# A change to a kernel

A Trainium2 kernel in raw Bass. Each change is traced through the code before it is run; then its result is given, and at the end why.

## The inputs

From the reference program:

~~~python
D_MODEL = 1024
BATCH = 1
SEQ = 512
DEPTH = 1
D_PLE = 256
HEAD_DIM = 64
ROPE_DIM = HEAD_DIM // 4
ROPE_THETA = 500000.0
N_HEADS_A = 8
N_HEADS_B = 8
WIDTH_A = N_HEADS_A * HEAD_DIM
WIDTH_B = N_HEADS_B * HEAD_DIM
N_IDX_HEADS = 8
IDX_DIM = 64
TOPK_MAX = 256
Q_BLOCK = 128
EPS = 1e-6
NEG = -1e30
SPLITS = (WIDTH_A, HEAD_DIM, HEAD_DIM, WIDTH_A,
          N_IDX_HEADS * IDX_DIM, IDX_DIM, N_IDX_HEADS,
          WIDTH_B, WIDTH_B, WIDTH_B, N_HEADS_B, WIDTH_B)
D_IN = sum(SPLITS)
ROPE_THETA_2 = 10000.0
BLOCK = 128
SWA_HEADS = 8
SWA_KV_HEADS = 2
SWA_GROUP = SWA_HEADS // SWA_KV_HEADS
WINDOW = 128
MLA_HEADS = 8
MLA_NOPE_DIM = 64
MLA_ROPE_DIM = 32
MLA_V_DIM = 64
MLA_QK_DIM = MLA_NOPE_DIM + MLA_ROPE_DIM
Q_LORA_RANK = 384
KV_LORA_RANK = 256
D_FF = -(-8 * D_MODEL // (3 * 256)) * 256
IN_WIDTH = int(sum(IN_SIZES))
IN_OFFSETS = [int(v) for v in np.cumsum(IN_SIZES)[:-1]]
_drawn_inputs = setup_inputs
def setup_inputs(seed=0):
    out = dict(first_inputs(seed))
    for name, value in second_inputs(seed + 1).items():
        if name != "x":
            out[name + "_2"] = value
    return out
def setup_inputs(seed=0):
    import zlib
    import numpy as np
    out = dict(_drawn_inputs(seed))
    spreads = {}
    factors = {'g_post': 4.427,
     'g_ple': 4.707,
     'mix_norm_g_2': 8.0,
     'swa_sinks_2': 182.463,
     'q_norm_g_2': 8.0,
     'kv_norm_g_2': 8.0,
     'ffn_norm_g_2': 5.708,
     'final_norm_g_2': 23.931}
    for name, (base, spread) in spreads.items():
        noise = np.random.default_rng([zlib.crc32(name.encode()), seed]).standard_normal(out[name].shape)
        drawn = base * np.exp(spread * noise) if base else spread * noise
        out[name] = __import__('jax').numpy.asarray(drawn.astype(out[name].dtype))
    for name, factor in factors.items():
        out[name] = (out[name] * factor).astype(out[name].dtype)
    return out
~~~

## The kernel

This version passes the check below. Parts that the changes do not touch are left out, as marked.

~~~python
from contextlib import ExitStack
import numpy as np
import concourse.bass as bass
from concourse import mybir
F32 = mybir.dt.float32
F32R = mybir.dt.float32r
BF16 = mybir.dt.bfloat16
ALU = mybir.AluOpType
ACT = mybir.ActivationFunctionType
P = 128
S = 512
NB = S // P
D = 1024
KD = D // P
DH = 64
# ... lines 16 to 24 left out
DFF = 2816
CH = 2048
# ... lines 27 to 62 left out
    for n, half, freqs in (
        ("1", 8, f(500000.0) ** (-np.arange(8, dtype=f) / f(8))),
        ("2", 32, f(10000.0) ** (-np.arange(0, 64, 2, dtype=f) / f(64))),
        ("3", 16, f(10000.0) ** (-np.arange(0, 32, 2, dtype=f) / f(32))),
    ):
# ... lines 68 to 71 left out
def halves_apart():
    head, half, f = np.meshgrid(np.arange(H), np.arange(2), np.arange(DH // 2), indexing="ij")
    at = S // 2 * (head // 4) + P * half + DH // 2 * (head % 4) + f
# ... lines 75 to 82 left out
def plan_weights():
    chunks, units = [], {}
    def unit(name, rows, per, pieces, heads=1):
        first, n = len(chunks), heads * sum(w for _, _, w in pieces)
        sizes = per if isinstance(per, list) else [per] * (rows // P // per)
        k = 0
        for size in sizes:
            off, ps = 0, []
            for arr, col, w in pieces:
                ps.append((arr, k * P, col, w, off, heads))
                off += w
            assert size * n <= CH
            chunks.append((size, n, ps, k))
            k += size
        units[name] = (first, len(sizes), rows // P, n)
# ... lines 98 to 126 left out
    for i in range(2, 4):
        unit(f"n{i}", D, 4, [(w2, O2_GA + 512 * i, 512)])
    for i in range(2):
        for n, arr in (("za", "w_o_swa_2"), ("zb", "w_o_mla_2")):
            unit(f"{n}{i}", WA, 4, [(arr, 512 * i, 512)])
    for i in range(2):
# ... lines 133 to 139 stand in the diff
          UNITS["kvl"][0], UNITS["kvl"][0] + 1, UNITS["ukv"][0]]
LAST_OF = {f + n - 1: name for name, (f, n, _, _) in UNITS.items()}
# ... lines 142 to 157 left out
def side_steps(unit, groups):
    first, n, _, _ = UNITS[unit]
# ... lines 160 to 163 left out
SIDE_FIRST = {"fox": 8, "dsa": 8, "swa": 10, "mla": 8}
# ... lines 165 to 168 left out
def side_count(name, i):
    first = SIDE_FIRST[name]
    done = first + min(SIDE_ALL - first, max(0, i - SIDE_FROM + 1))
    return done + sum(per * max(0, i - start + 1) for start, per in SIDE_TAIL[name])
def side_end(name, tile):
    step = 12 + 4 * (tile % 2) + 16 * (tile // 2)
    return next(i for i in range(NU + 9) if side_count(name, i) >= step)
PAIR_HI_AT, PAIR_LO_AT = {6: 2, 14: 3}, {6: 2, 14: 3}
# ... lines 177 to 182 stand in the diff
    use = {}
    def fill(stage, banks):
        use[stage] = []
        for b in banks:
            use[stage].append((b, count[b]))
            count[b] += 1
# ... lines 189 to 214 left out
    fill("norm2", [6, 7]); fill("pg0", four); fill("pg1", four)
    fill("norm3", [6, 7])
    fill("sq", four); fill("norm4", [6, 7]); fill("skv", four)
    fill("ql", four); fill("kvl", four)
    fill("t.sk", [4, 5, 6, 7])
    fill("t.cq", [4, 5, 6]); fill("t.ck", [7, 3])
    attention("swa")
    fill("t.kr", [6]); fill("uqn", four); fill("uqr", [4, 5, 6, 7])
    fill("ukn", four); fill("t.mq", [0, 1]); fill("ukv", [4, 5, 6, 7])
    attention("mla")
# ... lines 225 to 233 stand in the diff
    ctx = ExitStack()
    with ctx:
        def sb(name, shape, dt=F32):
            return ctx.enter_context(nc.sbuf_tensor(name, shape, dt))
        def sem(name):
            return ctx.enter_context(nc.semaphore(name))
        def place(name, offset, shape, dt=F32):
            with ExitStack() as st:
                if offset:
                    st.enter_context(nc.sbuf_tensor("below_" + name, [P, int(offset * 256)], F32))
                return st.enter_context(nc.sbuf_tensor(name, shape, dt))
        rT = sb("rT", [P, NB])
        ident = sb("ident", [P, P])
# ... lines 247 to 258 left out
        qs = sb("qs", [P, 2, H])
        lf_parts = sb("lf_parts", [P, 2, NB * H], F32R)
        sb("pad", [P, 40])
        w_raw = sb("w_raw", [P, 2, CH])
        w_hi = sb("w_hi", [P, 2, CH], F32R)
        w_lo = sb("w_lo", [P, 2, CH], F32R)
        aH = sb("aH", [P, KD, S], F32R)
        aL = sb("aL", [P, KD, S], F32R)
        rB = sb("rB", [P, S])
        ssum = sb("ssum", [P, S])
        sq = sb("sq", [P, 2, S])
        cst = place("cst", 106.5, [P, CST_W - P])
        cum_table = place("cum_table", 127, [P, S], F32R)
        xT = place("xT", 0, [P, KD, S])
# ... lines 273 to 333 left out
        gates2 = ([sgN0[:, j, :] for j in range(NB)] + [sgN1[:, j, :] for j in range(NB)]
                  + [sq[:, 0, :], sq[:, 1, :], ssum[:], sgN2[:]] + [sgN3[:, j, :] for j in range(NB)])
        uH2, uL2 = place("uH2", 40, [P, KD, S], F32R), place("uL2", 56, [P, KD, S], F32R)
# ... lines 337 to 347 stand in the diff
            return cst[:, o - P:o - P + w]
        def rope_tab(name, half):
# ... lines 350 to 354 left out
        w_hi_ready, w_lo_ready, w_used = sem("w_hi_ready"), sem("w_lo_ready"), sem("w_used")
# ... lines 356 to 380 left out
        p_hi_ready, p_lo_ready = sem("p_hi_ready"), sem("p_lo_ready")
        x_new, y_ready = sem("x_new"), sem("y_ready")
# ... lines 383 to 389 stand in the diff
        dve_step, act_step = sem("dve_step"), sem("act_step")
        first_half_hi = sem("first_half_hi")
        last_gate, last_y, last_square = sem("last_gate"), sem("last_y"), sem("last_square")
        rows_moved = sem("rows_moved")
# ... lines 394 to 399 stand in the diff
            return (qbT, kbT)[part][:, j, :].bitcast(F32R)
        def att_done(name):
            b, n = USE[name + ".o"][H - 1]
            return emptied[b], n + 1
        def wait_filled(eng, stage, i):
            b, n = USE[stage][i]
            eng.wait_ge(filled[b], n + 1)
        def wait_emptied(eng, stage, i):
            b, n = USE[stage][i]
            eng.wait_ge(emptied[b], n + 1)
        def bank_of(stage, i):
            return bank[USE[stage][i][0]]
        def empties(ins, stage, i):
            ins.then_inc(emptied[USE[stage][i][0]], 1)
        def wait_used(eng, c):
            if c in LAST_OF:
                wait_filled(eng, LAST_OF[c], len(USE[LAST_OF[c]]) - 1)
            else:
                eng.wait_ge(w_used, sum(1 for i in range(c + 1) if i not in LAST_OF))
# ... lines 419 to 425 left out
        def p_views(a, i, pt, part):
            h, b = a.units[i]
            at = [p_place(a, h, kb, b) for kb in p_order(a, h, b)]
# ... lines 429 to 438 left out
        def qi_ready(eng, part_, k):
            steps_ready, chunks_ready = ((qi_hi, w_hi_ready), (qi_lo, w_lo_ready))[part_]
            if k % 4 == 3:
                eng.wait_ge(chunks_ready, k // 4 + 1)
            else:
                eng.wait_ge(steps_ready, 3 * (k // 4) + k % 4 + 1)
        def qi_done(ins, part_, k):
            steps_ready, chunks_ready = ((qi_hi, w_hi_ready), (qi_lo, w_lo_ready))[part_]
            ins.then_inc(chunks_ready if k % 4 == 3 else steps_ready, 1)
        def summed(n, j):
            return 8 * (n - 1) + j - (1 if n > 3 or j == 8 and n == 3 else 0)
# ... lines 450 to 455 stand in the diff
            landed.append(total[c % 2])
        block = ctx.enter_context(nc.Block())
        @block.sync
        def _(sp_):
            sp_.dma_start(gv[:], dram["gains"]).then_inc(gains_landed, 16)
            xv = dram["xT"].rearrange("(k p) t -> p k t", p=P)
            def load(c):
                if c >= 2:
                    sp_.wait_ge(w_hi_ready, c - 1)
                    sp_.wait_ge(w_lo_ready, c - 1)
                per, n, ps, _ = CHUNKS[c]
                v = w_view(w_raw, c)
                for arr, r0, c0, w, off, heads in ps:
# ... lines 469 to 475 left out
                    sp_.dma_start(v[:, :, off:off + w], src).then_inc(w_landed[c % 2], 16)
            def load_cum(h):
                sp_.dma_start(cB[:, h % 2, :], cum_dram[h:h + 1, :].broadcast_to([P, S])).then_inc(cum_landed[h % 2], 16)
            def stack_head(h):
                sp_.wait_ge(pair_hi_ready, 2 * (h // 2) + 2)
                sp_.wait_ge(pair_lo_ready, 2 * (h // 2) + 2)
                r = slice(DH * (h % 2), DH * (h % 2) + DH)
                hi, lo = ([f(p, h // 2)[r, :] for p in range(2)] for f in (pair_hi, pair_lo))
# ... lines 484 to 487 left out
            arr, _, c0, w, _, _ = CHUNKS[0][2][0]
# ... lines 489 to 497 left out
            for c in range(2, len(CHUNKS)):
# ... lines 499 to 502 left out
                if c == UNITS["vb"][0]:
                    wait_emptied(sp_, "cum", 0)
                    sp_.dma_start(cum_dram, cT[:, :]).then_inc(cum_stored, 16)
                    sp_.wait_ge(cum_stored, 16)
# ... lines 507 to 511 left out
                if c == UNITS["qa"][0]:
                    for h in range(2, H):
                        wait_emptied(sp_, "fox.l", NB * (h - 1) - 1)
                        load_cum(h)
                        stack_head(h)
                if c == UNITS["wo0"][0] + 1:
                    sp_.wait_ge(u_lo_ready, 16)
                    sp_.dma_start(xT[:], xv).then_inc(x_back, 16)
                if c == UNITS["ya0"][0]:
                    sp_.wait_ge(u_lo_ready, 8)
                    sp_.dma_start(pr[:], dram["pT"].rearrange("(k p) t -> p k t", p=P)).then_inc(p_landed, 16)
                if c == UNITS["skv"][0]:
                    sp_.wait_ge(x_new, 16)
                    sp_.dma_start(x_dram, xT[:].rearrange("p k t -> p (k t)")).then_inc(x_stored, 16)
                    wait_filled(sp_, "wo1", NB - 1)
                    sp_.dma_start(rot[:].rearrange("p c t -> p (c t)"), dram["rot"]).then_inc(rot_landed, 16)
# ... lines 528 to 540 stand in the diff
        def _(pool):
            pool.memset(ones[:], 1.0).then_inc(ones_ready, 1)
            next_chunk = [2]
            pool.wait_ge(w_lo_ready, 2)
            def lo_through(c_end):
                for c in range(next_chunk[0], min(c_end + 1, len(CHUNKS))):
                    n = CHUNKS[c][0] * CHUNKS[c][1]
                    if c == UNITS["pg0"][0] + 1:
                        pool.wait_ge(x_new, 5)
                    if c == UNITS["sq"][0] + 1:
                        pool.wait_ge(w_landed[c % 2], landed[c])
                        wait_used(pool, c - 2)
                        for q in range(2):
                            at = slice(q * n // 4, (q + 1) * n // 4)
# ... lines 555 to 558 left out
                    if c in BY_DVE:
                        pool.wait_ge(w_lo_ready, c + 1)
                        next_chunk[0] = c + 1
                        continue
                    pool.wait_ge(w_hi_ready, c + 1)
                    pool.tensor_tensor(out=w_lo[:, c % 2, 0:n], in0=w_raw[:, c % 2, 0:n],
                                       in1=w_hi[:, c % 2, 0:n].bitcast(F32), op=ALU.subtract).then_inc(w_lo_ready, 1)
# ... lines 566 to 572 left out
            def lo_quarter(c, q):
                n = CHUNKS[c][0] * CHUNKS[c][1] // 4
                at = slice(q * n, q * n + n)
                if q == 0:
                    pool.wait_ge(w_hi_ready, c + 1)
                ins = pool.tensor_tensor(out=w_lo[:, c % 2, at], in0=w_raw[:, c % 2, at],
# ... lines 579 to 628 left out
        def _(act):
            nxt = [2]
            def hi_through(c_end):
                for c in range(nxt[0], min(c_end + 1, len(CHUNKS))):
                    n = CHUNKS[c][0] * CHUNKS[c][1]
                    act.wait_ge(w_landed[c % 2], landed[c])
                    if c >= 2:
                        wait_used(act, c - 2)
                    act.activation(w_hi[:, c % 2, 0:n], w_raw[:, c % 2, 0:n], ACT.Copy).then_inc(w_hi_ready, 1)
                    nxt[0] = c + 1
            def ahead(unit):
                first, n, _, _ = UNITS[unit]
                hi_through(first + n)
            def evac(stage, i, dst, src=None, scale=1.0):
                wait_filled(act, stage, i)
                src = bank_of(stage, i)[:] if src is None else src
                empties(act.activation(dst, src, ACT.Copy, scale=scale), stage, i)
# ... lines 646 to 665 left out
            def silu(g, j):
                wait_emptied(act, ("ga", "gb")[g], j)
                t = (gA, gB)[g][:, j, :]
                act.activation(t, t, ACT.Silu).then_inc(gate_ready, 1)
# ... lines 670 to 954 left out
            for i in range(8):
                o = (oA, oB)[i // 4]
                act.wait_ge(*att_done("swa" if i < 4 else "mla"))
                act.activation(uH2[:, i, :], o[:, i % 4, :], ACT.Copy).then_inc(u_hi_ready, 1)
                if i == 3:
                    ahead("za0")
            for q in range(8, 16):
                gate_sigmoid(2, q)
            ahead("zb0")
            sums_high(8, yA2, z_hi, "zb1", "wp0")
            for j in range(KD):
                if j % 4 == 0:
                    ahead(f"wp{j // 4}")
                wait_emptied(act, f"wp{j // 4}", j % 4)
                act.activation(aH[:, j, :], xT[:, j, :], ACT.Copy, scale=gv[:, GV["ffn"] + j:GV["ffn"] + j + 1]).then_inc(a_hi_ready, 1)
# ... lines 970 to 997 stand in the diff
            steps, ropes = [0], [0]
            def link(ins):
                steps[0] += 1
                ins.then_inc(dve_step, 1)
                dve.wait_ge(dve_step, steps[0])
            def once_low(dst, hi, src):
                splits[0] += 1
                dve.wait_ge(split_hi, splits[0])
                dve.tensor_tensor(out=dst, in0=src, in1=hi.bitcast(F32), op=ALU.subtract).then_inc(split_lo, 1)
            def mult(o, a, b):
                return dve.tensor_tensor(out=o, in0=a, in1=b, op=ALU.mult)
            def add_sq(n, j):
                dve.wait_ge(sq_ready, 8 * (n - 1) + j + 1)
                if j == 0:
                    if n > 1:
                        wait_filled(dve, f"norm{n - 1}", 0)
                    dve.tensor_copy(ssum[:], sq[:, 0, :]).then_inc(sum_ready, 1)
                else:
                    dve.wait_ge(sum_ready, summed(n, j))
                    dve.tensor_tensor(out=ssum[:], in0=ssum[:], in1=sq[:, j % 2, :], op=ALU.add).then_inc(sum_ready, 1)
# ... lines 1018 to 1054 left out
            def evac(stage, i, dst, src=None):
                wait_filled(dve, stage, i)
                empties(dve.tensor_copy(dst, bank_of(stage, i)[:] if src is None else src), stage, i)
# ... lines 1058 to 1115 left out
            def low_half(c, q):
# ... lines 1117 to 1123 left out
                ins = dve.tensor_tensor(out=w_lo[:, c % 2, at], in0=w_raw[:, c % 2, at],
# ... lines 1125 to 1272 left out
                    gate_tile("m1", i - 5, gates1[NB + i - 5])
# ... lines 1274 to 1290 left out
            def residual(n, gname, after, gnext):
                for j in range(9):
                    if j < 8:
                        g = gv[:, GV[gname] + j:GV[gname] + j + 1]
                        rows = bank_of("norm3", 1)[:] if n == 2 else rB[:]
                        ins = dve.scalar_tensor_tensor(out=tmp[:, j % 2, :], in0=oT[:, j, :], scalar=g, in1=rows,
# ... lines 1297 to 1427 left out
            for i in range(8):
# ... lines 1429 to 1432 left out
                dve.tensor_tensor(out=uL2[:, i, :], in0=o[:, i % 4, :], in1=uH2[:, i, :].bitcast(F32),
                                  op=ALU.subtract).then_inc(u_lo_ready, 1)
            blend(8, ("za", "zb"), yA2, yB2, z_hi, z_lo, gates2)
            dve.wait_ge(x_back, 32)
            for j in range(9):
                if j < 8:
                    wait_filled(dve, f"wp{j // 4}", j % 4)
                    empties(dve.tensor_tensor(out=xT[:, j, :], in0=bank_of(f"wp{j // 4}", j % 4)[:], in1=xT[:, j, :],
                                              op=ALU.add), f"wp{j // 4}", j % 4)
                if j >= 1:
# ... lines 1443 to 1477 stand in the diff
                b, n = USE[stage][i]
                if n:
                    pe.wait_ge(emptied[b], n)
                return bank[b]
            def fills(ins, stage, i):
                ins.then_inc(filled[USE[stage][i][0]], 1)
            def gemm(unit, in_hi, in_lo, token_major, in_ready=None, between=None, k_first=0, by_rows=False):
                first, n_chunks, _, _ = UNITS[unit]
                for c in range(first, first + n_chunks):
                    if c != first + n_chunks - 1 or by_rows:
                        for k in range(CHUNKS[c][0]):
                            if between and CHUNKS[c][3] + k == UNITS[unit][2] - 1:
                                between()
                            last = CHUNKS[c][3] + k == UNITS[unit][2] - 1
# ... lines 1492 to 1497 left out
            def part(unit, c, j, in_hi, in_lo, token_major, in_ready, k_first, k0, k1, turn=(ROUNDED, REST)):
                first, n_chunks, total, n = UNITS[unit]
                if k0 == 0 and j == 0 and ROUNDED in turn:
                    pe.wait_ge(w_hi_ready, c + 1)
# ... lines 1502 to 1505 left out
                wh, wl = w_view(w_hi, c), w_view(w_lo, c)
                for k in range(k0, k1):
                    kk = CHUNKS[c][3] + k
# ... lines 1509 to 1514 left out
                    if token_major:
                        tok = slice(j * P, (j + 1) * P)
                        o = out_b[:, 0:n]
                        pairs = {ROUNDED: ((ah[:, tok], wh[:, k, :]), (ah[:, tok], wl[:, k, :])), REST: ((al[:, tok], wh[:, k, :]),)}
                    else:
                        col = slice(j * P, (j + 1) * P)
# ... lines 1521 to 1533 left out
            def norm(n, busy=0):
# ... lines 1535 to 1540 left out
                if n == 3:
                    keep_busy(open_bank("sq", 0), 1)
                    for b in range(NB):
                        if b % 2 == 0:
                            pe.wait_ge(*((last_square, 1), (sq_ready, 24))[b // 2])
                        ins = pe.matmul(o[:, b:b + 1], sq[:, 1, b * P:(b + 1) * P], ones[:, 0:1], start=False, stop=True,
                                        skip_group_check=True)
# ... lines 1548 to 1563 left out
            def attention(name, scores, values, sc_, pt, v_stage=None):
                a = ATT[name]
                for i in range(NU + LAG_PV + 1):
                    if i < NU:
# ... lines 1568 to 1577 left out
                        if name == "fox":
                            ins = pe.matmul(o[:, b * P:(b + 1) * P], ident16[:], diag16[:], start=False, stop=True,
                                            skip_group_check=True)
# ... lines 1581 to 1694 left out
            for jb in range(NB):
                later = cum_table[:, 0:S - jb * P]
# ... lines 1697 to 1706 left out
            first = UNITS["gb"][0]
# ... lines 1708 to 1771 left out
            first = UNITS["ukv"][0]
# ... lines 1773 to 1782 left out
                      lambda h, kb: mvS[:, kb, h, :, :], sc2, pT2, "ukv")
            for n, u in enumerate(("za0", "zb0", "za1", "zb1")):
                gemm(u, uH2, uL2, False, u_from(None, 16 + 4 * (n % 2)), k_first=4 * (n % 2))
            for n in range(2):
                gemm(f"wp{n}", z_hi, z_lo, False, u_from(None, 24))
            first = UNITS["f0"][0]
            for k in range(CHUNKS[first][0]):
                for j in range(NB):
                    part("f0", first, j, aH, aL, False, a_ready(3), 0, k, k + 1)
            norm(5)
            for j in range(NB):
# ... lines 1794 to 1826 stand in the diff
def kernel(**inputs):
    import concourse.bacc as bacc
# ... lines 1829 to 1833 left out
    arrays["final_norm_g_2"] = np.ascontiguousarray(np.asarray(inputs["final_norm_g_2"]).reshape(1, D))
    arrays["xT"] = np.ascontiguousarray(np.asarray(inputs["x"])[0].T)
# ... lines 1836 to 1840 left out
    dram = {n: nc.dram_tensor(f"in_{n}", a.shape, mybir.dt.from_np(a.dtype), kind="ExternalInput").ap()
# ... lines 1842 to 1846 left out
~~~

## The check

Each version is built for the chip and then run in the instruction-level simulator with its race detector on. The run must end, and the outputs must be finite and agree with the reference within bounds. A version can fail by a data race, a semaphore race, a deadlock, NaN or inf, wrong values, a read of memory that it has not written, or a refusal by the build. The simulator fills memory that was never written with NaN and refuses most reads of bytes that still belong to an earlier tile.

## Change 1, to the kernel above

~~~diff
--- before.py
+++ after.py
@@ -133,7 +133,6 @@
         unit(f"wp{i}", D, 4, [("w_out_2", 512 * i, 512)])
     for i in range(DFF // 256):
         unit(f"f{i}", D, 4, [("w_gate_2", 256 * i, 256), ("w_up_2", 256 * i, 256)])
-    unit("down", DFF, 2, [("w_down_2", 0, D)])
     return chunks, units
 CHUNKS, UNITS = plan_weights()
 BY_DVE = [UNITS["ga"][0] + 1, UNITS["gb"][0] + 1, UNITS["pg0"][0], UNITS["sq"][0] + 1, UNITS["skv"][0],
@@ -177,6 +176,10 @@
 ROUNDS_KA, ROUNDS_PAIR, ROUNDS_VB, ROUNDS_NEXT = 2, 7, 1, 1
 PT_W = NB * (NB + 1)
 RING = 5
+PAIRS, EARLY, HT = DFF // 256, 9, S // 2
+STEPS = 2 * PAIRS
+FIRST_FOUR = (("p1", 1, 0), ("p6", 3, 3), ("p5", 2, 1), ("p4", 0, 2))
+LAST_THREE = {"p2": (2, 2), "p7": (1, 1), "p3": (0, 3)}
 LAG_R, LAG_T, LAG_HI, LAG_LO, LAG_PV = 2, 4, 4, 5, 8
 def plan_banks():
     count = [0] * 8
@@ -225,9 +228,12 @@
     for i, n in enumerate(("za0", "zb0", "za1", "zb1", "wp0", "wp1")):
         fill(n, ([0, 3, 6, 7], [1, 2, 4, 5])[i % 2])
     fill("f0", four); fill("norm5", [6, 7])
+    fill("xt", [4, 5, 6, 7] * 2)
     for i in range(1, DFF // 256):
         fill(f"f{i}", four)
-    fill("down", list(range(8)))
+    for product, banks in (("p1", (4, 5)), ("p6", (6, 7)), ("p5", (0, 1)), ("p4", (2, 3)),
+                           ("p2", (4, 5)), ("p7", (6, 7)), ("p3", (0, 1))):
+        fill(product, banks)
     return use
 USE = plan_banks()
 def build(nc, dram, out):
@@ -337,11 +343,17 @@
         yA2, yB2 = place("yA2", 72, [P, KD, S]), place("yB2", 88, [P, 2, S])
         zH2, zL2 = place("zH2", 92, [P, NB, S], F32R), place("zL2", 100, [P, NB, S], F32R)
         z_hi, z_lo = ([t[:, j, :] for t in pair for j in range(NB)] for pair in ((zH2, uH2), (zL2, uL2)))
-        NF = DFF // P
-        fH, fL = place("fH", 16, [P, NF, S], F32R), place("fL", 60, [P, NF, S], F32R)
-        fg, fu = place("fg", 104, [P, 2, S]), place("fu", 108, [P, 2, S])
-        gfin = place("gfin", 104, [P, D])
-        xr = xT[:, :, :].rearrange("p a b -> p (a b)").rearrange("p (b d) -> p b d", b=NB)
+        fg, fu = place("fg", 121, [P, 2, S]), place("fu", 125, [P, 2, S])
+        first_hi, first_lo = ([place(f"first_{n}{j}", 16 + 8 * j + at, [P, 4, HT], F32R) for j in range(EARLY)]
+                              for n, at in (("hi", 0), ("lo", 4)))
+        later = [place(f"later{i}", 4 * i, [P, 4, HT]) for i in range(PAIRS - EARLY)]
+        last_raw = place("last_raw", 88, [P, PAIRS, 3, HT])
+        x_turned, xr = place("x_turned", 72, [P, NB, D]), place("xr", 32, [P, NB, D])
+        m1, gfin = place("m1", 48, [P, 2, S]), place("gfin", 52, [P, D])
+        third_raw, t3 = place("third_raw", 8, [P, CH]), place("t3", 4, [P, S])
+        last_hi, last_lo = ([a[:, 4:7, :].rearrange("p k t -> p (k t)").rearrange("p (r q t) -> p r q t", r=2, q=3)[:, r] for r in range(2)]
+                            + [place(f"last_{n}{r}", 56 + 6 * (r - 2) + at, [P, 3, HT], F32R)[:] for r in (2, 3)]
+                            for n, a, at in (("hi", aH, 0), ("lo", aL, 3)))
         oT, eT = yB, yA
         def tab(name):
             o, w = _C[name]
@@ -383,7 +395,13 @@
         ql_sq, ql_r, ql_scaled = sem("ql_sq"), sem("ql_r"), sem("ql_scaled")
         c_hi_ready, c_lo_ready = sem("c_hi_ready"), sem("c_lo_ready")
         kr_split, q_roped = sem("kr_split"), sem("q_roped")
-        ff_act, ff_prod, ff_hi, ff_lo = sem("ff_act"), sem("ff_prod"), sem("ff_hi"), sem("ff_lo")
+        ff_act, ff_done = sem("ff_act"), sem("ff_done")
+        first_split_hi, first_split_lo = sem("first_split_hi"), sem("first_split_lo")
+        last_split_hi, last_split_lo = sem("last_split_hi"), sem("last_split_lo")
+        down_landed = [sem(f"down_landed{i}") for i in range(3)]
+        down_summed, down_hi, down_lo, down_used = sem("down_summed"), sem("down_hi"), sem("down_lo"), sem("down_used")
+        pre_landed, pre_summed, pre_stored = sem("pre_landed"), sem("pre_summed"), sem("pre_stored")
+        tok_stored, tok_back, fin_sum = sem("tok_stored"), sem("tok_back"), sem("fin_sum")
         fin_ready, fin_sq, fin_rms, stored = sem("fin_ready"), sem("fin_sq"), sem("fin_rms"), sem("stored")
         fin_bias, fin_inv = sem("fin_bias"), sem("fin_inv")
         half_scaled = [sem(f"half_scaled{i}") for i in range(2)]
@@ -394,6 +412,8 @@
         rot_landed, q_hi_moved, q_lo_moved = sem("rot_landed"), sem("q_hi_moved"), sem("q_lo_moved")
         x_dram = nc.dram_tensor("x_scratch", (P, KD * S), F32, kind="Internal").ap()
         cum_dram = nc.dram_tensor("cum_scratch", (H, S), F32, kind="Internal").ap()
+        tok_dram = nc.dram_tensor("tok_scratch", (P, NB * D), F32, kind="Internal").ap()
+        sums_dram = nc.dram_tensor("sums_scratch", (PAIRS - 1, P, 2 * D), F32, kind="Internal").ap()
         def pair_hi(part, j):
             return ((tQ, tK), (oddQ, oddK))[j % 2][part][:, :].bitcast(F32R)
         def pair_lo(part, j):
@@ -450,6 +470,27 @@
         def w_view(buf, c):
             per, n, _, _ = CHUNKS[c]
             return buf[:, c % 2, 0:per * n].rearrange("p (k n) -> p k n", n=n)
+        n_chunks = len(CHUNKS)
+        def down_raw(d):
+            return third_raw[:, :] if d % 3 == 0 else w_raw[:, (n_chunks + d % 3 - 1) % 2, :]
+        def down_part(part_, d):
+            if d % 3 == 2:
+                return (aH, aL)[part_][:, 0:4, :].rearrange("p k t -> p (k t)")
+            return (w_hi, w_lo)[part_][:, (n_chunks + d % 3) % 2, :]
+        def down_landed_by(d):
+            return sum(16 if i == PAIRS - 1 else 32 for i in range(d % 3, d + 1, 3))
+        def down_done(eng, n):
+            if n == PAIRS:
+                wait_filled(eng, "p4", 1)
+            else:
+                eng.wait_ge(down_used, n if n < PAIRS else n - 1)
+        def pair_of(d):
+            k = 2 * (d % PAIRS)
+            return dram["w_down_2"][0, k * P:(k + 2) * P, :].rearrange("(k p) n -> p k n", p=P)
+        def first_slot(j):
+            return j if j < EARLY else j - EARLY
+        def first_raw(j):
+            return later[0] if j < EARLY else later[j - EARLY]
         landed, total = [], [0, 0]
         for c, (per, _, ps, _) in enumerate(CHUNKS):
             total[c % 2] += sum(16 * (per if heads > 1 else 1) for _, _, _, _, _, heads in ps) if c >= 2 else 0
@@ -528,13 +569,40 @@
                 if c == UNITS["za0"][0]:
                     wait_emptied(sp_, "mla.o", H - 1)
                     sp_.dma_start(xT[:].rearrange("p k t -> p (k t)"), x_dram).then_inc(x_back, 16)
-                if c == UNITS["down"][0] + 4:
-                    sp_.wait_ge(ff_lo, NF)
+                if c == UNITS["f3"][0]:
+                    for i in range(8):
+                        wait_emptied(sp_, "xt", i)
+                    sp_.dma_start(tok_dram, x_turned[:].rearrange("p b d -> p (b d)")).then_inc(tok_stored, 16)
+            for d in range(STEPS):
+                if d == 0:
+                    sp_.wait_ge(pre_stored, 32 * (PAIRS - 1))
+                elif d < 3:
+                    sp_.wait_ge(w_hi_ready, n_chunks - 2 + d)
+                    sp_.wait_ge(w_lo_ready, n_chunks - 2 + d)
+                else:
+                    sp_.wait_ge(down_lo, d - 2)
+                raw, j = down_raw(d), d % PAIRS
+                if d == PAIRS - 1:
+                    sp_.dma_start(raw.rearrange("p (k n) -> p k n", n=D), pair_of(d)).then_inc(down_landed[d % 3], 16)
+                elif d < PAIRS:
+                    sp_.dma_start(raw[:, 0:S], pair_of(d)[:, 0, 0:S]).then_inc(down_landed[d % 3], 16)
+                    sp_.dma_start(raw[:, S:CH], sums_dram[j, :, S:CH]).then_inc(down_landed[d % 3], 16)
+                else:
+                    first = sums_dram[j, :, 0:S] if j < PAIRS - 1 else pair_of(d)[:, 0, S:D]
+                    sp_.dma_start(raw[:, S:D], first).then_inc(down_landed[d % 3], 16)
+                    sp_.dma_start(raw[:, D:CH], pair_of(d)[:, 1, :]).then_inc(down_landed[d % 3], 16)
+                if d == 7:
+                    sp_.wait_ge(tok_stored, 16)
+                    sp_.wait_ge(down_used, 4)
+                    sp_.dma_start(xr[:].rearrange("p b d -> p (b d)"), tok_dram).then_inc(tok_back, 16)
+                if d == 8:
+                    sp_.wait_ge(down_used, 5)
                     sp_.dma_start(gfin[:], dram["final_norm_g_2"].broadcast_to([P, D])).then_inc(small_landed, 16)
-            for b in range(NB):
-                for half in (1, 0):
+            for n in range(NB):
+                b = (n + 2) % NB
+                for half in (0, 1):
                     at = slice(S * half, S * half + S)
-                    sp_.wait_ge(half_scaled[half], b + 1)
+                    sp_.wait_ge(half_scaled[half], n + 1)
                     sp_.dma_start(out[0, b * P:(b + 1) * P, at], xr[:, b, at]).then_inc(stored, 16)
             sp_.wait_ge(stored, 32 * NB)
         @block.gpsimd
@@ -970,28 +1038,85 @@
                 square(5, j, xT[:, j, :])
             hi_through(UNITS["f0"][0] + 1)
             rms(5)
-            for f in range(DFF // 256):
-                ahead(f"f{f}")
+            def x_out(n):
+                for i in range(4 * n, 4 * n + 4):
+                    evac("xt", i, x_turned[:, i % 4, S * n:S * n + S])
+            def first_high(j):
+                if j >= EARLY:
+                    act.wait_ge(down_used, j - EARLY + 1)
+                elif j == 7:
+                    act.wait_ge(tok_stored, 16)
+                act.wait_ge(ff_done, j + 1)
+                act.activation(first_hi[first_slot(j)][:], first_raw(j)[:], ACT.Copy).then_inc(first_split_hi, 1)
+            def last_high(j):
+                if j < 2:
+                    wait_used(act, n_chunks - 1)
+                elif j < 4:
+                    down_done(act, 7)
+                else:
+                    down_done(act, PAIRS + j - 3)
+                act.activation(last_hi[j % 4], last_raw[:, j], ACT.Copy).then_inc(last_split_hi, 1)
+            def down_high(d):
+                if d == 0:
+                    wait_used(act, n_chunks - 2)
+                elif d < 3:
+                    wait_used(act, n_chunks - 1)
+                else:
+                    down_done(act, d - 2)
+                if d % PAIRS == PAIRS - 1:
+                    act.wait_ge(down_summed, d // PAIRS + 1)
+                else:
+                    act.wait_ge(down_landed[d % 3], down_landed_by(d))
+                at = slice(0 if d < PAIRS else S, CH)
+                act.activation(down_part(0, d)[:, at], down_raw(d)[:, at], ACT.Copy).then_inc(down_hi, 1)
+            def silu(f):
                 for j in range(2):
                     wait_emptied(act, f"f{f}", j)
                     act.activation(fg[:, j, :], fg[:, j, :], ACT.Silu).then_inc(ff_act, 1)
-                for j in range(2):
-                    t = 2 * f + j
-                    act.wait_ge(ff_prod, t + 1)
-                    act.activation(fH[:, t, :], fg[:, j, :], ACT.Copy).then_inc(ff_hi, 1)
-            hi_through(len(CHUNKS) - 1)
-            for b in range(NB):
+            for f in range(PAIRS - 1):
+                hi_through(UNITS[f"f{f}"][0] + 1)
+                if f:
+                    act.wait_ge(pre_stored, 32 * f)
+                act.dma_start(third_raw[:].rearrange("p (k n) -> p k n", n=D), pair_of(f)).then_inc(pre_landed, 16)
+                ahead(f"f{f}")
+                if f < 2:
+                    x_out(f)
+                silu(f)
+                if f < EARLY:
+                    first_high(f)
+                act.wait_ge(pre_summed, f + 1)
+                act.dma_start(sums_dram[f, :, 0:S], t3[:]).then_inc(pre_stored, 16)
+                act.dma_start(sums_dram[f, :, S:CH], third_raw[:, S:CH]).then_inc(pre_stored, 16)
+            ahead(f"f{PAIRS - 1}")
+            for d in range(3):
+                down_high(d)
+            silu(PAIRS - 1)
+            for d in range(3, PAIRS):
+                down_high(d)
+                if d == 4 or d == 5:
+                    first_high(EARLY + d - 4)
+                if d >= 7:
+                    last_high(d - 7)
+            for d in range(PAIRS, STEPS):
+                down_high(d)
+                if d == PAIRS + 1:
+                    for i in range(2):
+                        wait_filled(act, "p1", i)
+                        empties(act.activation(m1[:, i, :], bank_of("p1", i)[:], ACT.Copy), "p1", i)
+                if 4 <= d - PAIRS + 1 <= PAIRS - 1:
+                    last_high(d - PAIRS + 1)
+            for n in range(NB):
+                b = (n + 2) % NB
                 for half in range(2):
-                    i = 2 * b + half
-                    wait_filled(act, "down", i)
-                    act.activation(sq[:, half, :], bank_of("down", i)[:], ACT.Square,
+                    act.wait_ge(fin_sum, 2 * n + half + 1)
+                    act.activation(sq[:, half, :], xr[:, b, S * half:S * half + S], ACT.Square,
                                    accum_out=qs[:, half, b:b + 1]).then_inc(fin_sq, 1)
-                act.wait_ge(fin_bias, b + 1)
-                act.wait_ge(fin_sq, 2 * b + 2)
+                act.wait_ge(fin_bias, n + 1)
+                act.wait_ge(fin_sq, 2 * n + 2)
                 act.activation(rT[:, b:b + 1], qs[:, 1, b:b + 1], ACT.Sqrt, scale=1.0 / D,
                                bias=qs[:, 0, 4 + b:5 + b]).then_inc(fin_rms, 1)
-                act.wait_ge(fin_inv, b + 1)
-                act.wait_ge(fin_ready, b + 1)
+                act.wait_ge(fin_inv, n + 1)
+                act.wait_ge(fin_ready, n + 1)
                 act.activation(xr[:, b, 0:S], xr[:, b, 0:S], ACT.Copy, scale=qs[:, 1, 4 + b:5 + b]).then_inc(half_scaled[0], 1)
         @block.vector
         def _(dve):
@@ -1443,35 +1568,141 @@
                     low_x(3, j - 1, "ffn")
                     add_sq(5, j - 1)
             rms(5)
-            for f in range(DFF // 256):
-                if f:
-                    dve.wait_ge(ff_lo, 2 * f)
+            def minus(o, a, b):
+                return dve.tensor_tensor(out=o, in0=a, in1=b, op=ALU.subtract)
+            def plus(o, a, b):
+                return dve.tensor_tensor(out=o, in0=a, in1=b, op=ALU.add)
+            def sums_into(w11, w12, w21, w22):
+                link(minus(w12, w12, w11))
+                link(minus(w22, w22, w12))
+                return minus(w21, w21, w22)
+            def pre_sums(f):
+                dve.wait_ge(pre_landed, 16 * (f + 1))
+                w11, w12, w21, w22 = (third_raw[:, S * i:S * i + S] for i in range(4))
+                minus(t3[:], w22, w12)
+                sums_into(w11, w12, w21, w22).then_inc(pre_summed, 1)
+            def down_sums(d):
+                dve.wait_ge(down_landed[d % 3], down_landed_by(d))
+                w11, w12, w21, w22 = (down_raw(d)[:, S * i:S * i + S] for i in range(4))
+                if d < PAIRS:
+                    sums_into(w11, w12, w21, w22).then_inc(down_summed, 1)
+                else:
+                    minus(w12, w22, w12).then_inc(down_summed, 1)
+            def down_low(d):
+                dve.wait_ge(down_hi, d + 1)
+                at = slice(0 if d < PAIRS else S, CH)
+                minus(down_part(1, d)[:, at], down_raw(d)[:, at], down_part(0, d)[:, at].bitcast(F32)).then_inc(down_lo, 1)
+            def first_low(j):
+                dve.wait_ge(first_split_hi, j + 1)
+                minus(first_lo[first_slot(j)][:], first_raw(j)[:], first_hi[first_slot(j)][:].bitcast(F32)).then_inc(first_split_lo, 1)
+            def last_low(j):
+                dve.wait_ge(last_split_hi, j + 1)
+                minus(last_lo[j % 4], last_raw[:, j], last_hi[j % 4].bitcast(F32)).then_inc(last_split_lo, 1)
+            def gates_out(f):
                 for j in range(2):
                     wait_filled(dve, f"f{f}", j)
                     empties(mult(fg[:, j, :], bank_of(f"f{f}", j)[:], rB[:]), f"f{f}", j)
                 for j in range(2):
                     wait_filled(dve, f"f{f}", 2 + j)
                     empties(mult(fu[:, j, :], bank_of(f"f{f}", 2 + j)[:], rB[:]), f"f{f}", 2 + j)
-                    wait_emptied(dve, f"f{f}", 2 + j)
-                    dve.wait_ge(ff_act, 2 * f + j + 1)
-                    mult(fg[:, j, :], fg[:, j, :], fu[:, j, :]).then_inc(ff_prod, 1)
-                for j in range(2):
-                    t = 2 * f + j
-                    dve.wait_ge(ff_hi, t + 1)
-                    dve.tensor_tensor(out=fL[:, t, :], in0=fg[:, j, :], in1=fH[:, t, :].bitcast(F32),
-                                      op=ALU.subtract).then_inc(ff_lo, 1)
+            def operands(f):
+                raw = first_raw(f)
+                wait_emptied(dve, f"f{f}", 2)
+                dve.wait_ge(ff_act, 2 * f + 1)
+                mult(raw[:, 1:3, :].rearrange("p q t -> p (q t)"), fg[:, 0, :], fu[:, 0, :])
+                wait_emptied(dve, f"f{f}", 3)
+                dve.wait_ge(ff_act, 2 * f + 2)
+                mult(last_raw[:, f, 2, :], fg[:, 1, 0:HT], fu[:, 1, 0:HT])
+                link(mult(raw[:, 0, :], fg[:, 1, HT:S], fu[:, 1, HT:S]))
+                link(plus(raw[:, 2, :], raw[:, 2, :], raw[:, 0, :]))
+                link(minus(raw[:, 3, :], raw[:, 2, :], raw[:, 1, :]))
+                minus(last_raw[:, f, 0, :], last_raw[:, f, 2, :], raw[:, 3, :])
+                minus(last_raw[:, f, 1, :], raw[:, 0, :], raw[:, 3, :]).then_inc(ff_done, 1)
+            for f in range(PAIRS - 1):
+                pre_sums(f)
+                gates_out(f)
+                if f == 0:
+                    for i in range(4):
+                        wait_filled(dve, "xt", i)
+                operands(f)
+                if f < EARLY:
+                    first_low(f)
+            down_low(0)
+            gates_out(PAIRS - 1)
+            for d in range(1, 3):
+                down_low(d)
+            dve.wait_ge(pre_stored, 32 * (PAIRS - 1))
+            operands(PAIRS - 1)
+            for d in range(3, PAIRS):
+                if d == PAIRS - 1:
+                    down_sums(d)
+                down_low(d)
+                if d == 4 or d == 5:
+                    first_low(EARLY + d - 4)
+                if d >= 7:
+                    last_low(d - 7)
+            for d in range(PAIRS, PAIRS + 2):
+                down_low(d)
+            dve.wait_ge(tok_back, 16)
+            def corner(product, first_token, column):
+                for i in range(2):
+                    at = xr[:, first_token + i, S * column:S * column + S]
+                    wait_filled(dve, product, i)
+                    empties(plus(at, bank_of(product, i)[:], at), product, i)
+            corner("p6", 0, 1)
+            corner("p5", 2, 1)
+            extra = [(t, c, i) for t, c in ((0, 1), (2, 1), (2, 0)) for i in range(2)]
+            for d in range(PAIRS + 2, STEPS):
+                if d == STEPS - 1:
+                    down_sums(d)
+                down_low(d)
+                if d == PAIRS + 2:
+                    corner("p4", 2, 0)
+                if 4 <= d - PAIRS + 1 <= PAIRS - 1:
+                    last_low(d - PAIRS + 1)
+                if d == PAIRS + 3:
+                    for i in range(2):
+                        wait_emptied(dve, "p1", i)
+                    for product in ("p6", "p5", "p4"):
+                        wait_emptied(dve, product, 1)
+                if d >= PAIRS + 3 and extra:
+                    first_token, column, i = extra.pop(0)
+                    at = xr[:, first_token + i, S * column:S * column + S]
+                    plus(at, at, m1[:, i, :])
             dve.wait_ge(small_landed, 48)
             low_at, high_at = slice(0, S), slice(S, D)
-            for b in range(NB):
-                dve.wait_ge(fin_sq, 2 * b + 1)
+            def fin_add(n):
+                b, i = (n + 2) % NB, n % 2
+                for half, at in enumerate((low_at, high_at)):
+                    product = "p7" if n < 2 else ("p2", "p3")[half]
+                    wait_filled(dve, product, i)
+                    plus(xr[:, b, at], bank_of(product, i)[:], xr[:, b, at]).then_inc(fin_sum, 1)
+            def fin_gain(n):
+                b = (n + 2) % NB
+                dve.wait_ge(fin_sq, 2 * n + 1)
                 dve.tensor_scalar(qs[:, 0, 4 + b:5 + b], qs[:, 0, b:b + 1], 1.0 / D, EPS,
                                   ALU.mult, ALU.add).then_inc(fin_bias, 1)
-                mult(xr[:, b, low_at], bank_of("down", 2 * b)[:], gfin[:, low_at]).then_inc(fin_ready, 1)
-                dve.wait_ge(fin_rms, b + 1)
+                mult(xr[:, b, low_at], xr[:, b, low_at], gfin[:, low_at]).then_inc(fin_ready, 1)
+            def fin_scale(n):
+                b = (n + 2) % NB
+                dve.wait_ge(fin_rms, n + 1)
                 dve.reciprocal(qs[:, 1, 4 + b:5 + b], rT[:, b:b + 1]).then_inc(fin_inv, 1)
-                dve.wait_ge(fin_inv, b + 1)
-                dve.scalar_tensor_tensor(out=xr[:, b, high_at], in0=bank_of("down", 2 * b + 1)[:], scalar=qs[:, 1, 4 + b:5 + b],
+                dve.wait_ge(fin_inv, n + 1)
+                dve.wait_ge(fin_sum, 2 * n + 2)
+                dve.scalar_tensor_tensor(out=xr[:, b, high_at], in0=xr[:, b, high_at], scalar=qs[:, 1, 4 + b:5 + b],
                                          in1=gfin[:, high_at], op0=ALU.mult, op1=ALU.mult).then_inc(half_scaled[1], 1)
+            fin_add(0)
+            fin_add(1)
+            fin_gain(0)
+            fin_gain(1)
+            fin_scale(0)
+            fin_scale(1)
+            fin_add(2)
+            fin_gain(2)
+            fin_scale(2)
+            fin_add(3)
+            fin_gain(3)
+            fin_scale(3)
         @block.tensor
         def _(pe):
             def open_bank(stage, i):
@@ -1794,33 +2025,62 @@
                 part("f0", first + 1, j, aH, aL, False, a_ready(3), 0, 0, CHUNKS[first + 1][0])
                 if j == 1:
                     spread(5)
+            def turn_x(n):
+                for i in range(4 * n, 4 * n + 4):
+                    o = open_bank("xt", i)
+                    for j in range(4):
+                        ins = pe.transpose(o[:, j * P:(j + 1) * P], xT[:, 4 * n + j, (i % 4) * P:(i % 4 + 1) * P], ident[:])
+                    fills(ins, "xt", i)
+            turn_x(0)
             for f in range(1, DFF // 256):
                 gemm(f"f{f}", aH, aL, False)
-            for i in (4, 5, 6, 7, 0, 1, 2, 3):
-                b, half = i // 2, i % 2
-                o = open_bank("down", i)
-                for j in range(4):
-                    pe.matmul(o[:, j * P:(j + 1) * P], xT[:, 4 * half + j, b * P:(b + 1) * P], ident[:], start=(j == 0), stop=False,
-                              is_transpose=True, skip_group_check=True)
-            first, n_chunks, _, _ = UNITS["down"]
-            for c in range(first, first + n_chunks):
-                pe.wait_ge(w_hi_ready, c + 1)
-                pe.wait_ge(w_lo_ready, c + 1)
-                wh, wl = w_view(w_hi, c), w_view(w_lo, c)
-                pe.wait_ge(ff_lo, min(2 * (c - first) + 2, NF))
-                per = CHUNKS[c][0]
-                for i in range(8):
-                    b, half = i // 2, i % 2
-                    tok, col = slice(b * P, (b + 1) * P), slice(512 * half, 512 * half + 512)
-                    for k in range(per):
-                        kk = (c - first) * per + k
-                        for m, (l, r) in enumerate(((fH, wh), (fH, wl), (fL, wh))):
-                            ins = pe.matmul(bank_of("down", i)[:], l[:, kk, tok], r[:, k, col],
-                                            start=False, stop=(kk == NF - 1 and m == 2), skip_group_check=True)
-                    if c == first + n_chunks - 1:
-                        fills(ins, "down", i)
-                if c != first + n_chunks - 1:
-                    ins.then_inc(w_used, 1)
+                if f == 1:
+                    turn_x(1)
+            def product(name, i, d, hi, lo, w_at, start, stop):
+                tok = slice(i * P, (i + 1) * P)
+                col = slice(S * w_at, S * w_at + S)
+                wh, wl = (down_part(part_, d)[:, col] for part_ in range(2))
+                for m, (l, r) in enumerate(((hi, wh), (hi, wl), (lo, wh))):
+                    ins = pe.matmul(bank_of(name, i)[:], l[:, tok], r, start=start and m == 0, stop=stop and m == 2,
+                                    skip_group_check=True)
+                return ins
+            for d in range(PAIRS):
+                pe.wait_ge(down_lo, d + 1)
+                pe.wait_ge(first_split_lo, d + 1)
+                for name, q, w_at in FIRST_FOUR:
+                    hi, lo = first_hi[first_slot(d)][:, q, :], first_lo[first_slot(d)][:, q, :]
+                    for i in range(2):
+                        if d == 0:
+                            open_bank(name, i)
+                        ins = product(name, i, d, hi, lo, w_at, d == 0, d == PAIRS - 1)
+                        if d == PAIRS - 1:
+                            fills(ins, name, i)
+                if d != PAIRS - 1:
+                    ins.then_inc(down_used, 1)
+            def last(name, i, d):
+                q, w_at = LAST_THREE[name]
+                j = d - PAIRS
+                if d == PAIRS:
+                    open_bank(name, i)
+                return product(name, i, d, last_hi[j % 4][:, q, :], last_lo[j % 4][:, q, :], w_at, False, d == STEPS - 1)
+            for d in range(PAIRS, STEPS - 3):
+                pe.wait_ge(down_lo, d + 1)
+                pe.wait_ge(last_split_lo, d - PAIRS + 1)
+                for name in ("p2", "p7", "p3"):
+                    for i in range(2):
+                        ins = last(name, i, d)
+                ins.then_inc(down_used, 1)
+            for i in range(2):
+                for d in range(STEPS - 3, STEPS):
+                    pe.wait_ge(down_lo, d + 1)
+                    pe.wait_ge(last_split_lo, d - PAIRS + 1)
+                    ins = last("p7", i, d)
+                fills(ins, "p7", i)
+            for i in range(2):
+                for name in ("p2", "p3"):
+                    for d in range(STEPS - 3, STEPS):
+                        ins = last(name, i, d)
+                    fills(ins, name, i)
 NAMES = ["w_in", "w_branch_a", "w_branch_b", "w_merge", "w_out", "w_ple", "w_ple_gate", "b_forget",
          "w_in_2", "swa_sinks_2", "w_uq_2", "w_ukv_2", "w_o_swa_2", "w_o_mla_2", "w_out_2", "w_gate_2",
          "w_up_2", "w_down_2"]
~~~

### Trace

1. The hunks in order.
   - The unit "down" leaves `plan_weights`, so the weight chunks now end at f10.
   - New constants: PAIRS 11, EARLY 9, HT 256, STEPS 22.
   - `plan_banks`: "xt" on banks 4 to 7 twice, then p1 (4,5), p6 (6,7), p5 (0,1), p4 (2,3), p2 (4,5), p7 (6,7), p3 (0,1).
   - New SBUF places: fg, fu, first_hi/lo, later, last_raw, x_turned, xr, m1, gfin, third_raw, t3, last_hi/lo.
   - New semaphores and the scratch tensors tok_dram and sums_dram.
   - New helpers for the down buffers.
   - Sync loads 22 down steps, and saves and restores the turned x.
   - Scalar issues the pre-sum DMAs and makes the high parts.
   - Vector makes the sums, the low parts, the corner additions and the tail.
   - Tensor turns x in two halves and runs seven products.

2. SBUF map. `place` puts `int(offset * 256)` floats below the tensor, so an offset counts KiB, and every place starts from the same base, because each earlier one has been released. `xT = place("xT", 0, [P, KD, S])` is 8 tiles of 2 KiB, bytes 0 to 16 KiB. The slots first_hi/lo 0 to 8 fill 16 to 88, last_raw 88 to 121, fg 121 to 125, fu 125 to 129. x_turned is 72 to 88, so it shares first slots 7 and 8; `elif j == 7: act.wait_ge(tok_stored, 16)` stands before slot 7 is written, and slot 8 follows on the same engine. later[0] is 0 to 4, later[1] is 4 to 8, t3 is 4 to 6, third_raw is 8 to 16. All four of these lie inside xT: t3 is xT tile 2, and third_raw is xT tiles 4 to 7.

3. Who still reads xT once these names come into use? `turn_x(n)` transposes `xT[:, 4 * n + j, ...]` for j from 0 to 3. `turn_x(0)` reads tiles 0 to 3 (0 to 8 KiB) after f0. `turn_x(1)` reads tiles 4 to 7 (8 to 16 KiB), only after `gemm("f1", ...)`.

4. Vector at f = 0. The order is `pre_sums(f)`, `gates_out(f)`, then `wait_filled(dve, "xt", i)` for i from 0 to 3, then `operands(f)`. The wait covers later[0], tiles 0 and 1. But `pre_sums(0)` comes earlier and does `minus(t3[:], w22, w12)` after nothing but `dve.wait_ge(pre_landed, 16)`. That write lands in xT tile 2. Could pre_landed imply that `turn_x(0)` is over? It is incremented by the DMA that Scalar issues at f = 0, after `hi_through(UNITS["f0"][0] + 1)` and with no wait on "xt"; `if f:` skips even the pre_stored wait. Scalar's earlier `rms(5)` can follow only the norm's sums, and on the Tensor queue those come before the later f0 parts and `turn_x(0)`. So no printed wait orders the Tensor read of tile 2 against the Vector write to t3.

5. The DMA itself at f = 0 writes 8 KiB of w_down rows over tiles 4 to 7. `turn_x(1)` needs all of f1. Chunk f1's first high part comes from `ahead("f0")`, and its second from `hi_through(UNITS["f1"][0] + 1)` at Scalar's f = 1; both stand after the f = 0 DMA in Scalar's stream. So tiles 4 to 7 are overwritten before they are turned: f1's banks are the ones `gates_out(0)` empties, and Vector runs that after `pre_sums(0)` has waited for 16. The second half of the residual would hold weights or their sums rather than x.

6. At f = 1 Scalar waits `pre_stored` 32 and issues the next DMA into third_raw, before `x_out(0)` in that stream is followed by `x_out(1)`. `x_out(1)`, which would wait for the turned tiles, stands after that DMA. PE's `turn_x(1)` waits on banks emptied by `x_out(0)` and on f1, not on this DMA. Write and read are unordered here too. On completion the Trainium skill's DMA page says that only the full semaphore count shows data landed, and Tensor waits on no such count for this buffer.

7. Might the old xT be needed only through a copy? tok_dram is stored from x_turned, and x_turned is filled from the "xt" banks by `x_out`. No printed line turns from x_dram, so the overwritten tiles are really the source.

8. Remaining places: accumulation. p2, p7 and p3 run with start=False on the banks of p1, p6 and p5. The PSUM page of the Trainium skill states that engine reads leave the written bits alone, so they add on. `open_bank` at d = 11 waits for each earlier product to be emptied: p1 by Scalar at d = 12, p6 and p5 by `corner`. Scalar reaches d = 12 with `down_done(10)`, that is down_used 10, which Tensor gives at d = 9. No cycle appears.

9. Ring counts. down_used is 10 after d = 9, skips d = 10, and is 11 + m after d = 11 + m. `down_high(13)` asks for n = 11, which is p4 filled, the end of step 10. `down_high(21)` asks 19 - 1 = 18, given at d = 18, the last loop trip. `last_high(4)` asks 12 - 1 = 11, the use of slot 0 at d = 11; `last_high(10)` asks 17, the use at d = 17. `last_high(2)` waits 7, which frees first slots 5 and 6 (56 to 72 KiB) under last slots 2 and 3.

10. Raw buffers. d = 1 waits for the splits of chunk n_chunks - 2 and d = 2 for n_chunks - 1, matching the w_raw slots. d = 0 waits pre_stored 320, so third_raw is free by then. later[1] over t3 is guarded by the pre_stored wait before `operands(10)`.

11. Weighing. The ring and bank counts hold. What does not hold is xT's lifetime: t3 and third_raw are written while tiles 2 and 4 to 7 are still to be read by the transposes. The values would also come out wrong, but the unordered accesses of step 4 are met first, and the detector sees missing order on any schedule. The forecast is a data race on SBUF between the Tensor transposes of xT and the pre-sum writes into t3 and third_raw.

Verdict before the run: it fails with a data race (chance of passing: 5 in 100).

### Result

The version failed with a data race.

~~~text
RaceCondition: Single-core race (core 0)
READ(xT) without proper synchronization with prior op WRITE(t3) which is DVE instruction #1308, but this READ is only synchronized with DVE instructions through #1306.
Prior Instruction I-5473 : DVE TensorTensor wait:S[pre_landed]>=16 out=[dt.float32@t3_set:[[512, 128], [1, 512]]] in=[dt.float32@third_raw_set+1536:[[2048, 128], [1, 512]], dt.float32@third_raw_set+512:[[2048, 128], [1, 512]]] op=AluOpType.subtract 
Current Instruction I-11328 :  PE Matmult out=[dt.float32@bank4_set+256:[[512, 128], [1, 128]]] in=[dt.float32@ident_set:[[128, 128], [1, 128]], dt.float32@xT_set+1024:[[4096, 128], [1, 128]]] start_tensor_calc=True stop_tensor_calc=True is_transpose=True tile_size=(128, 128) tile_position=(0, 0) 
~~~

## Trying a fix

Steps 4 to 6 found this: DVE #1308, I-5473, is the f = 0 write of t3; I-11328 is turn_x(0) reading tile 2, xT_set+1024. All turns and evacuations must precede the first pre-sum DMA. The tail also needs fin_scale(0) before fin_gain(1): Scalar's fin_inv wait otherwise blocks fin_sq 3.

~~~diff
--- before.py
+++ after.py
@@ -1074,4 +1074,6 @@
                     wait_emptied(act, f"f{f}", j)
                     act.activation(fg[:, j, :], fg[:, j, :], ACT.Silu).then_inc(ff_act, 1)
+            x_out(0)
+            x_out(1)
             for f in range(PAIRS - 1):
                 hi_through(UNITS[f"f{f}"][0] + 1)
@@ -1080,6 +1082,4 @@
                 act.dma_start(third_raw[:].rearrange("p (k n) -> p k n", n=D), pair_of(f)).then_inc(pre_landed, 16)
                 ahead(f"f{f}")
-                if f < 2:
-                    x_out(f)
                 silu(f)
                 if f < EARLY:
@@ -1695,6 +1695,6 @@
             fin_add(1)
             fin_gain(0)
+            fin_scale(0)
             fin_gain(1)
-            fin_scale(0)
             fin_scale(1)
             fin_add(2)
@@ -2033,8 +2033,7 @@
                     fills(ins, "xt", i)
             turn_x(0)
+            turn_x(1)
             for f in range(1, DFF // 256):
                 gemm(f"f{f}", aH, aL, False)
-                if f == 1:
-                    turn_x(1)
             def product(name, i, d, hi, lo, w_at, start, stop):
                 tok = slice(i * P, (i + 1) * P)
~~~

Scalar now waits for all eight xt fills before it issues the first DMA into third_raw, and pre_landed carries that order to Vector's t3 write. The second turn needs only x_out(0), so no cycle appears, and bank counts are unchanged. In the tail, fin_scale(0) releases fin_inv before Vector asks for fin_sq 3. The long down phase never ran in order, so a hidden race or wrong values remain the main risk. Chance of passing: 72 in 100.

The patched version passed the check.

The race is gone, and `pre_landed` now carries the turns' order to the `t3` write. No run tested the tail reorder alone, and the patched version was not run on a chip. "All turns and evacuations must precede" is too strong: the shared bytes ask only for the turns, and those of tiles 0 to 3 only before the writes over them. `x_out(0)` comes in because `turn_x(1)` reuses banks 4 to 7; `x_out(1)` need not precede the DMA once its fills are waited for. The patch moves the second turn ahead of f1 on Tensor's queue. That no cycle appears also rests on `rms(5)` and `spread(5)`, whose bodies are left out; the passing run supports it. Vector's "xt" waits are now redundant.

## Why change 1 failed

The rule, from the message and the code: a write over bytes that two SBUF names share needs an order after the last reader of the old tile. Before the change no feed-forward buffer lay on xT: `fH` began at 16 KiB. The down products' transposes therefore read xT unharmed, and `xr`, a view of xT, was written only in the tail.

The tail holds a second fault by the code, which no run printed. Scalar's n = 0 pass waits for `fin_inv` 1, which `fin_scale(0)` gives. In Vector's stream `fin_gain(1)` stood before `fin_scale(0)`, and its wait for `fin_sq` 3 needs Scalar's n = 1 pass. The rule: an engine must not wait for its partner's next pass before it has given what ends the partner's present one.

A chip could be harmed by the race: the Trainium skill's architecture overview says that engines run in parallel unless a semaphore separates them. Any overwritten tile would feed the residual (not run). For tiles 4 to 7 the waits of step 5 put the first DMA's write before the turn, so there the loss does not depend on timing.

The trace in hindsight. The forecast of a data race was right. Step 4 decided it, naming the very pair that the message prints.

Step 4 leaned on `rms(5)`, whose body is left out. Steps 5 and 6 named a further fault, the third_raw DMA over tiles 4 to 7 before `turn_x(1)`. The message does not report it and no run isolated it, but the printed waits support it. In the patched version both `x_out` calls precede that DMA, and they wait for every turn.

The trace checked the products' banks and counts and did not walk the tail, where the cross wait on `fin_inv` and `fin_sq` stood. The race stopped the first run, so it shows nothing of that wait. The patched version keeps the ring and bank counts of steps 8 to 10, and they passed with it.

To carry over. When a change places new scratch buffers over a live SBUF tensor, compute which of its tiles each buffer covers, then check that the first write, by DMA or engine, is ordered after the last reader of those tiles, directly or through other waits, first loop trip included. Then walk two engines that exchange semaphores side by side to the end, since a race can hide a deadlock.
